# A change to a kernel

A Trainium2 kernel in Tile. Each change is traced through the code before it is run; then its result is given, and at the end why.

## The inputs

From the reference program:

~~~python
D_MODEL = 1024
BATCH = 1
SEQ = 512
DEPTH = 2
GRID_W = 64
CTX_LEN = 256
N_HEADS = 8
N_KV_HEADS = 2
HEAD_DIM = 64
Q_GROUP = N_HEADS // N_KV_HEADS
WINDOW = 128
ATTN_BLOCK = 128
ROPE_THETA = 10000.0
D_SSM = D_MODEL // 2
SSM_GROUP = 16
N_SSM_GROUPS = D_SSM // SSM_GROUP
SSM_STATE = 64
N_EXPERT_GROUPS = 4
EXPERTS_PER_GROUP = 8
N_EXPERTS = N_EXPERT_GROUPS * EXPERTS_PER_GROUP
TOP_K = 2
D_EXPERT = D_MODEL // 2
MOE_BLOCK = 128
Q_W = N_HEADS * HEAD_DIM
KV_W = N_KV_HEADS * HEAD_DIM
D_IN = Q_W + 2 * KV_W + D_SSM + 2 * D_MODEL
EPS = 1e-6
NEG_INF = -1e30
F32 = jnp.float32
kernel_name = 'hybrid_s5_swa_hmoe_prefix'
_drawn_inputs = setup_inputs
def setup_inputs(seed: int = 0) -> dict:
    key = jax.random.key(seed)
    ks = iter(jax.random.split(key, 40))
    nrm = lambda shape: jax.random.normal(next(ks), shape, F32)
    L2 = (DEPTH, 2, N_SSM_GROUPS)
    return {
        'x': nrm((BATCH, SEQ, D_MODEL)),
        'c': nrm((BATCH, D_MODEL)),
        'ctx': nrm((BATCH, CTX_LEN, D_MODEL)),
        'c_ctx': nrm((D_MODEL,)),
        'w_mod': nrm((DEPTH, D_MODEL, 6 * D_MODEL)) * (0.5 * D_MODEL ** -0.5),
        'b_mod': nrm((DEPTH, 6 * D_MODEL)) * 0.01,
        'g_norm1': 1.0 + 0.01 * nrm((DEPTH, D_MODEL)),
        'g_norm2': 1.0 + 0.01 * nrm((DEPTH, D_MODEL)),
        'w_in': nrm((DEPTH, D_MODEL, D_IN)) * D_MODEL ** -0.5,
        'attn_sink': 0.1 * nrm((DEPTH, N_HEADS)),
        'ssm_lam_re': -0.5 + 0.01 * nrm(L2 + (SSM_STATE,)),
        'ssm_lam_im': jnp.pi * jnp.arange(SSM_STATE, dtype=F32) + 0.01 * nrm(L2 + (SSM_STATE,)),
        'ssm_log_dt': jax.random.uniform(next(ks), L2, F32, minval=math.log(1e-3), maxval=math.log(1e-1)),
        'ssm_b_re': nrm(L2 + (SSM_STATE, SSM_GROUP)) * (2 * SSM_GROUP) ** -0.5,
        'ssm_b_im': nrm(L2 + (SSM_STATE, SSM_GROUP)) * (2 * SSM_GROUP) ** -0.5,
        'ssm_c_re': nrm(L2 + (SSM_GROUP, SSM_STATE)) * SSM_STATE ** -0.5,
        'ssm_c_im': nrm(L2 + (SSM_GROUP, SSM_STATE)) * SSM_STATE ** -0.5,
        'ssm_d': nrm((DEPTH, D_SSM)),
        'w_glu': nrm((DEPTH, D_SSM, D_SSM)) * D_SSM ** -0.5,
        'w_br_attn': nrm((DEPTH, Q_W, D_MODEL)) * Q_W ** -0.5,
        'w_br_ssm': nrm((DEPTH, D_SSM, D_MODEL)) * D_SSM ** -0.5,
        'w_out': nrm((DEPTH, D_MODEL, D_MODEL)) * D_MODEL ** -0.5,
        'w_router_group': nrm((DEPTH, D_MODEL, N_EXPERT_GROUPS)) * D_MODEL ** -0.5,
        'w_router_expert': nrm((DEPTH, D_MODEL, N_EXPERTS)) * D_MODEL ** -0.5,
        'w_exp_gate': nrm((DEPTH, N_EXPERTS, D_MODEL, D_EXPERT)) * D_MODEL ** -0.5,
        'w_exp_up': nrm((DEPTH, N_EXPERTS, D_MODEL, D_EXPERT)) * D_MODEL ** -0.5,
        'w_exp_down': nrm((DEPTH, N_EXPERTS, D_EXPERT, D_MODEL)) * D_EXPERT ** -0.5,
        'g_final': 1.0 + 0.01 * nrm((D_MODEL,)),
    }
def setup_inputs(seed=0):
    import zlib
    import numpy as np
    out = dict(_drawn_inputs(seed))
    spreads = {}
    factors = {'b_mod': 3.569,
     'g_norm1': 8.0,
     'g_norm2': 4.457,
     'attn_sink': 8.0,
     'ssm_lam_re': 8.0,
     'ssm_lam_im': 3.062,
     'ssm_log_dt': 3.433,
     'ssm_b_re': 3.676,
     'ssm_b_im': 3.594,
     'ssm_c_re': 3.769,
     'ssm_c_im': 4.125,
     'g_final': 6.238}
    for name, (base, spread) in spreads.items():
        noise = np.random.default_rng([zlib.crc32(name.encode()), seed]).standard_normal(out[name].shape)
        drawn = base * np.exp(spread * noise) if base else spread * noise
        out[name] = __import__('jax').numpy.asarray(drawn.astype(out[name].dtype))
    for name, factor in factors.items():
        out[name] = (out[name] * factor).astype(out[name].dtype)
    return out
~~~

## The kernel

This version passes the check below. Parts that the changes do not touch are left out, as marked.

~~~python
import math
from contextlib import ExitStack
import concourse.bass as bass
import concourse.tile as tile
from concourse import mybir
from concourse.bass import ds
F32 = mybir.dt.float32
F32R = mybir.dt.float32r
BF = mybir.dt.bfloat16
I32 = mybir.dt.int32
AF = mybir.ActivationFunctionType
OP = mybir.AluOpType
AX = mybir.AxisListType
ET = mybir.EngineType
D = 1024
S_LAT = 512
S_CTX = 256
NT = 6
DEPTH = 2
DIN = 3328
E_N = 32
DE = 512
CAP = 64
NB_MAX = 24
TWO_PI = 2.0 * math.pi
MAGIC = 12582912.0
EPS = 1e-6
C_ID = 0
C_J = 128
C_M01 = 256
C_EM = 384
C_EA = 401
C_R8 = 418
C_I64 = 426
C_EB = 490
C_TOK = 522
C_I24 = 538
C_ID16 = 562
C_K = 578
C_LT = 578
C_MP = 706
C_MN = 834
C_N = 962
O_U, O_K, O_V, O_Q, O_GS, O_GA = 0, 512, 640, 768, 1280, 2304
# ... lines 45 to 76 left out
def rope_table(np):
    f = 10000.0 ** (-np.arange(16, dtype=np.float64) / 16)
    t = np.arange(S_LAT)
    o = np.zeros((2, 2, 2, 2, 16, S_LAT), np.float32)
    for rc, pos in enumerate((t // 64, t % 64)):
        a = f[:, None] * pos[None, :]
        o[0, :, rc, :] = np.cos(a)
        o[1, :, rc, 0] = -np.sin(a)
        o[1, :, rc, 1] = np.sin(a)
    return o.reshape(2, 128, S_LAT).transpose(1, 0, 2)
def dap(ap, off, dims):
    return bass.AP(tensor=ap.tensor, offset=ap.offset + off, ap=[list(x) for x in dims])
N_MAIN, N_MT, N_MW, N_TEMP, N_LOW, N_FB = 24, 8, 6, 8, 7, 4
def weave(*lists):
    items = []
    for n, lst in enumerate(lists):
        for i, f in enumerate(lst):
            items.append(((i + 0.5) / len(lst), n, i, f))
    for _, _, _, f in sorted(items, key=lambda t: t[:3]):
        f()
class K:
    def __init__(self, es, tc, d, dbg=None):
# ... lines 99 to 101 left out
        self.last_wm = {}
        self.xw = 0
        ent = es.enter_context
        self.const = ent(tc.tile_pool(name="const", bufs=1))
        self.main = ent(tc.tile_pool(name="main", bufs=1))
        self.temp = ent(tc.tile_pool(name="temp", bufs=N_TEMP))
        self.low = ent(tc.tile_pool(name="low", bufs=N_LOW))
        self.sm = ent(tc.tile_pool(name="sm", bufs=1))
        self.dram = ent(tc.tile_pool(name="scr", bufs=1, space=bass.MemoryType.DRAM))
        self.psum = ent(tc.tile_pool(name="ps", bufs=1, space=bass.MemoryType.PSUM))
    def m4(self, shape, name, dt=F32):
        return self.main.tile(shape, dt, tag="m4", name=name, bufs=N_MAIN)
    def mt(self, shape, name, dt=F32):
        return self.main.tile(shape, dt, tag="mt", name=name, bufs=N_MT)
    def mw(self, shape, name, dt=F32):
        return self.main.tile(shape, dt, tag="mw", name=name, bufs=N_MW)
    def t4(self, shape, name, dt=F32):
        return self.temp.tile(shape, dt, tag="t4", name=name)
    def s2k(self, shape, name, dt=F32):
        return self.low.tile(shape, dt, tag="s2k", name=name)
    def b1(self, name):
        return self.psum.tile([128, 512], F32, tag="b1", name=name, bufs=2)
    def a1(self, name):
        return self.psum.tile([128, 512], F32, tag="a1", name=name, bufs=2)
    def s2(self, name):
        return self.psum.tile([128, 1024], F32, tag="s2", name=name, bufs=2)
    def dma(self, out, in_):
        return self.nc.sync.dma_start(out, in_)
    def st(self, out, in_):
        return self.nc.scalar.dma_start(out, in_)
    def copy(self, out, in_):
        self.flip ^= 1
        if self.flip:
            return self.nc.vector.tensor_copy(out, in_)
        return self.nc.scalar.activation(out, in_, AF.Copy)
    def tap(self, name, ap):
        if name in self.dbg:
            self.nc.sync.dma_start(self.dbg[name], ap)
    def split(self, x, hi, lo, eng=None, scale=1.0):
        self.nc.scalar.activation(hi, x, AF.Copy, scale=scale)
        if scale != 1.0:
            self.nc.vector.scalar_tensor_tensor(lo, x, scale, hi.bitcast(F32), op0=OP.mult, op1=OP.subtract)
        else:
            (eng or self.nc.gpsimd).tensor_sub(lo, x, hi.bitcast(F32))
    def w3(self, src, shape, name, eng=None):
        raw = self.mw(shape, name)
        self.dma(raw, src)
        hi = self.mw(shape, name + "h", F32R)
        lo = self.mw(shape, name + "l", F32R)
        self.split(raw, hi, lo, eng)
        return hi, lo
    def w3h(self, src, name, eng=None):
        raw = self.s2k([128, 4, 128], name)
        self.dma(raw, src)
        w = self.mw([128, 2, 4, 128], name + "s", F32R)
        self.split(raw, w[:, 0], w[:, 1], eng)
        return w[:, 0], w[:, 1]
    def mm3(self, ps, w, x, start, stop):
        (wh, wl), (xh, xl) = w, x
        mm = self.nc.tensor.matmul
        mm(ps, wh, xh, start=start, stop=False)
        mm(ps, wh, xl, start=False, stop=False)
        mm(ps, wl, xh, start=False, stop=stop)
    def setup(self):
        nc, d = self.nc, self.d
        self.cT = self.const.tile([128, 8, 2], F32, name="cT")
        self.dma(self.cT, d["cc"])
        self.c = self.const.tile([128, C_K], F32, name="ctab")
# ... lines 170 to 173 left out
        self.bfc = self.const.tile([128, 4, 128], BF, name="bfc")
# ... lines 175 to 177 left out
        self.onesb = self.const.tile([128, 128], BF, name="onesb")
        nc.vector.memset(self.onesb, 1.0)
        self.cst = self.const.tile([128, 2], F32, name="cst")
        nc.vector.memset(self.cst[:, 0:1], EPS)
        nc.vector.memset(self.cst[:, 1:2], math.pi / 2)
        cs = self.const.tile([128, 8, 2], F32, name="cs")
        nc.scalar.activation(cs, self.cT, AF.Silu)
        self.ccT = self.const.tile([128, 8, 32], F32, name="ccT")
        nc.vector.tensor_copy(self.ccT.rearrange("p k (a r) -> p k a r", r=2),
                              cs[:, :, None, :].to_broadcast([128, 8, 16, 2]))
        self.zer = self.const.tile([128, 8], F32, name="zer")
        nc.vector.memset(self.zer, 0.0)
        self.xo = self.dram.tile([NT * 128, D], F32, name="xo")
    def mod(self, l):
        nc, d = self.nc, self.d
        w = d["w_mod"][l].rearrange("(p k) n -> p k n", k=8)
        md = self.dram.tile([2, 6144], F32, name=f"md{l}")
# ... lines 195 to 211 left out
            def begin(i=i, st=st, p0=p0):
                st["b"] = self.s2k([128, 512], "brow")
                for q in range(4):
                    self.dma(st["b"][32 * q:32 * q + 32],
                             dap(d["b_mod"], l * 6144 + (i * 4 + q) * 512, [[0, 32], [1, 512]]))
                if i != 1:
                    st["g"] = self.s2k([128, 512], "grow")
                    for q in range(2):
                        self.dma(st["g"][p0 + 32 * q:p0 + 32 * q + 32],
                                 dap(d["g_norm1" if i == 0 else "g_norm2"], l * D + q * 512, [[0, 32], [1, 512]]))
            def end(i=i, st=st, p0=p0):
                if "b" not in st:
                    begin(i, st, p0)
                brow, gr = st["b"], st.get("g")
                row = self.s2k([128, 512], "modrow")
                nc.vector.tensor_add(row, st["ps"][:, :512], brow)
                if i != 1:
                    nc.vector.scalar_tensor_tensor(row[p0:p0 + 64], row[p0:p0 + 64], 1.0, gr[p0:p0 + 64],
                                                   op0=OP.add, op1=OP.mult)
                for q in range(4):
                    (nc.gpsimd.dma_start if l == 0 and i == 0 else self.st)(dap(md, (i * 4 + q) * 512, [[6144, 2], [1, 512]]), row[32 * q:32 * q + 2])
            rounds.append(([begin] if l == 0 and i == 0 else []) + [lambda kk=kk, part=part: part(kk) for kk in range(4)] + [end])
        return rounds, md
    def vload(self, t, md, r, v, act=False):
        (self.nc.gpsimd.dma_start if act else self.dma)(t, dap(md, r * 6144 + v * D, [[0, 128], [1, D]]))
        return t
    def vrow(self, md, r, v, name, al=None, act=False):
        return self.vload((al or self.m4)([128, D], name), md, r, v, act)
    def rstd(self, xt, st=None):
        nc = self.nc
        st = st if st is not None else self.sm.tile([128, 2], F32, tag="rstd", name="rstd", bufs=4)
        junk = self.s2k([128, D], "junk", BF)
        nc.scalar.activation(junk, xt, AF.Square, accum_out=st[:, 0:1])
        nc.scalar.activation(st[:, 1:2], st[:, 0:1], AF.Sqrt, scale=1.0 / D, bias=self.cst[:, 0:1])
        nc.vector.reciprocal(st[:, 1:2], st[:, 1:2])
        return st[:, 1:2]
    def norm_mod(self, xt, out, G, SH, rs=None, eng=None):
        nc = self.nc
        nc.vector.scalar_tensor_tensor(out, xt, self.rstd(xt) if rs is None else rs, G, op0=OP.mult, op1=OP.mult)
        (eng or nc.vector).tensor_add(out, out, SH)
    def alloc_hT(self):
        self.hl = [[self.m4([128, 2, 512], "hTl" + "hl"[i], F32R) for _ in range(4)] for i in range(2)]
        self.hc = [[self.m4([128, 4, 256], "hTc" + "hl"[i], F32R) for _ in range(2)] for i in range(2)]
# ... lines 255 to 274 left out
    def xl(self, k):
        return self.hl[0][k // 2][:, k % 2], self.hl[1][k // 2][:, k % 2]
    def xc(self, k):
        return self.hc[0][k // 4][:, k % 4], self.hc[1][k // 4][:, k % 4]
    def win(self, l, c0, name, eng=None):
        return self.w3(self.d["w_in"][l].rearrange("(k p) n -> p k n", p=128)[:, :, c0:c0 + 128], [128, 8, 128], name,
                       eng=eng)
    def gemm(self, w, lat=True, ctx=True, name="pg"):
        wh, wl = w
        pl = pc = None
        if lat:
            pl = self.b1(name + "l")
            for k in range(8):
                self.mm3(pl, (wh[:, k], wl[:, k]), self.xl(k), k == 0, k == 7)
        if ctx:
            pc = self.b1(name + "c")
            for k in range(8):
                self.mm3(pc[:, :256], (wh[:, k], wl[:, k]), self.xc(k), k == 0, k == 7)
        return pl, pc
    def u_tile(self, l, m):
        nc = self.nc
        pl, pc = self.gemm(self.win(l, O_U + m * 128, "wu"), name="pu")
        ut = self.t4([128, 8, 128], "ut")
        nc.vector.tensor_copy(ut[:, :, 32:96], pl.rearrange("p (c s) -> p s c", s=8))
        cv = pc[:, :256].rearrange("p (c s) -> p s c", s=8)
        nc.scalar.activation(ut[:, :, 0:32], cv, AF.Copy)
        nc.scalar.activation(ut[:, :, 96:128], cv, AF.Copy)
        for s in range(8):
            self.dma(dap(self.ud, s * 16 * 4096 + m * 8 * 128, [[128, 8], [4096, 16], [1, 128]]), ut[:, s])
    def rope(self, out, ps):
        nc = self.nc
        raw = self.s2k([128, 512], "rraw")
        nc.scalar.activation(raw, ps, AF.Copy)
        sw = self.s2k([128, 512], "rsw")
        nc.vector.stream_shuffle(sw, raw, [(i + 16) % 32 for i in range(32)])
        nc.gpsimd.tensor_mul(sw, sw, self.rt[:, 1])
        nc.vector.tensor_mul(out, ps, self.rt[:, 0])
        nc.vector.tensor_add(out, out, sw)
    def k_tile(self, l):
        pl, pc = self.gemm(self.win(l, O_K, "wk"), name="pk")
        self.kT = self.m4([128, 768], "kT")
        self.copy(self.kT[:, :256], pc[:, :256])
        self.rope(self.kT[:, 256:], pl)
    def v_tile(self, l):
        nc = self.nc
        pl, pc = self.gemm(self.win(l, O_V, "wv"), name="pv")
        vT = self.t4([128, 768], "vT")
        self.copy(vT[:, :256], pc[:, :256])
        self.copy(vT[:, 256:], pl)
        self.v = self.m4([128, NT, 128], "v")
        for t0, n in ((0, 2), (2, 4)):
            ps = self.a1("pvt")
            for t in range(n):
                nc.tensor.transpose(ps[:, t * 128:t * 128 + 128], vT[:, (t0 + t) * 128:(t0 + t + 1) * 128], self.ident)
            self.copy(self.v[:, t0:t0 + n], ps[:, :n * 128].rearrange("p (t e) -> p t e", t=n))
    def q_tile(self, l, g, ctx_out):
        if g % 2 == 0:
            self.ql.append(self.m4([128, 2, 512], "qTl"))
        pl, pc = self.gemm(self.win(l, O_Q + g * 128, "wq"), ctx=ctx_out, name="pq")
        if ctx_out:
            self.copy(self.qc[:, g], pc[:, :256])
        self.rope(self.ql[g // 2][:, g % 2], pl)
    def attn_prep(self, l, ctx_out):
        nc = self.nc
        sink = self.sm.tile([128, 8], F32, tag="sink", name="sink")
        self.dma(sink, dap(self.d["attn_sink"], l * 8, [[0, 128], [1, 8]]))
        self.nsink = self.sm.tile([128, 8], F32, tag="nsink", name="nsink")
        nc.vector.tensor_scalar(self.nsink, sink, -1.0, None, op0=OP.mult)
    def attn_alloc(self, ctx_out):
        self.al = [self.m4([128, 2, 512], "al") for _ in range(2)]
        self.ac = self.m4([128, 4, 256], "ac") if ctx_out else None
    def attn_part(self, T, gh):
# ... lines 347 to 365 left out
        st = self.sm.tile([128, 5, 2, 2], F32, tag="ast", name="ast", bufs=2)
        P = {}
# ... lines 368 to 400 left out
        for i, kt in enumerate(keys):
# ... lines 402 to 406 left out
            PT = self.s2k([128, 512], "PT")
# ... lines 408 to 417 left out
    def ssm_prep(self, l, s, par=None):
        nc, d = self.nc, self.d
        V = nc.vector
        sm = self.sm
        tab = self.t4([128, 24, 32], "stab")
        used = []
        def t32(name):
            used.append(name)
            return tab[:, len(used) - 1]
        if par is None:
            par = sm.tile([128, 3, 32], F32, tag="spar", name="spar")
# ... lines 429 to 448 left out
        V.tensor_scalar(r, r, math.pi, -math.pi, op0=OP.min, op1=OP.max)
        rt = t32("srt")
        V.tensor_scalar(rt, r, 1.0 / TWO_PI, None, op0=OP.mult)
        e1, ex, p, msk = t32("se1"), t32("sex"), t32("sp"), sm.tile([128, 32], mybir.dt.uint32, tag="smsk", name="smsk")
        xc = t32("sxc")
# ... lines 454 to 490 left out
        b = self.t4([128, 32, 17], "spb")
        V.tensor_mul(a, rt[:, :, None].to_broadcast([128, 32, 17]),
                     self.c[:, None, C_EA:C_EA + 17].to_broadcast([128, 32, 17]))
        V.tensor_scalar(b, a, MAGIC, MAGIC, op0=OP.add, op1=OP.subtract)
        V.tensor_sub(a, a, b)
        keep = sm.tile([128, 2, 32], F32, tag="skeep", name="skeep")
# ... lines 497 to 521 left out
        dd = sm.tile([128, 8], F32, tag="sdd", name="sdd")
        self.dma(dd, d["ssd"][l])
        kd = self.dram.tile([32, 16, 240], F32, name=f"kd{l}")
        yd = self.dram.tile([128, 32 * 96], F32, name=f"yd{l}")
        kf = self.dram.tile([128, 4096], F32, name=f"kf{l}")
# ... lines 527 to 530 left out
        def P(ri):
            return pw[:, ri, g0:g0 + 4, o:o + 8, None].to_broadcast(sh)
        def M(ri):
            return BC[r][:, ri, g0:g0 + 4, None, :].to_broadcast(sh)
# ... lines 535 to 543 left out
    def ssm_W(self, s, b, E, t4=False):
        W = (self.t4 if t4 else self.mt)([128, 2, 4, 8, 16], "sW")
        self.outer(s, W, b * 4, 0, 1, False, E)
        s["W"][b] = W
    def ssm_mats(self, l, s, b):
        nc = self.nc
        V, G = nc.vector, nc.gpsimd
        g0 = b * 4
        UD = self.m4([128, 2, 4, 128], "UD")
# ... lines 553 to 567 left out
        CA = self.mt([128, 2, 4, 8, 16], "sCA")
        self.outer(s, CA, g0, 8, 0, True, V)
        s["mats"][b] = dict(CA=CA, rot=rot, U=UD[:, 0], D0=UD[:, 1], Kf=Kf)
    def ssm_win(self, s, b):
        nc = self.nc
        W = s["W"].pop(b)
        Win = self.mt([128, 2, 4, 128], "sWin")
        for ri in range(2):
            pt = self.a1("pWt")
            for g in range(4):
                nc.tensor.transpose(pt[:, g * 128:g * 128 + 128], W[:, ri, g].rearrange("p s m -> p (s m)"), self.ident)
            self.copy(Win[:, ri], pt.rearrange("p (g c) -> p g c", g=4))
        s["mats"][b]["Win"] = Win
    def ssm_kern(self, l, s, c):
        nc = self.nc
        V = nc.vector
# ... lines 584 to 586 left out
        for dr in range(2):
            r0 = dr * 64
            for gq in range(2):
                W = s["W"][2 * c + gq]
# ... lines 591 to 604 left out
        tk = self.sm.tile([128, 2, 16], F32, tag="tk", name="tk")
# ... lines 606 to 613 left out
    def ssm_kern1(self, l, s, c):
        g0 = c * 8
        kd = s["kd"]
        KT = self.t4([128, 8, 128], "KT")
        for t in range(8):
            self.dma(KT[t * 16:t * 16 + 16], dap(kd, g0 * 3840 + (7 - t) * 16, [[240, 16], [3840, 8], [1, 128]]))
        s["KT"] = KT
    def ssm_kern2(self, l, s, c):
        nc = self.nc
        g0 = c * 8
        KT = s["KT"]
        Kf = self.t4([128, 8, 128], "Kfs")
        for hf in range(2):
            pt = self.a1("pKt")
            for g in range(4):
                nc.tensor.transpose(pt[:, g * 128:g * 128 + 128], KT[:, hf * 4 + g], self.ident)
            self.copy(Kf[:, hf * 4:hf * 4 + 4], pt.rearrange("p (g c) -> p g c", g=4))
        self.st(dap(s["kf"], g0 * 128, [[4096, 128], [1, 1024]]), Kf.rearrange("p g c -> p (g c)"))
    def ssm_pre(self, l, par=None):
        s = {}
        prep = self.ssm_prep(l, s, par)
        out = [[lambda: next(prep, None)] for _ in range(5)]
        for c in range(4):
            out.append([lambda c=c: self.ssm_W(s, 2 * c, self.nc.vector, l),
                        lambda c=c: self.ssm_W(s, 2 * c + 1, self.nc.gpsimd, l),
                        lambda c=c: self.ssm_kern(l, s, c)])
            out.append([lambda c=c: self.ssm_kern1(l, s, c)])
            out.append([lambda c=c: self.ssm_kern2(l, s, c)])
        return s, out
    def ssm_in(self, l, s, b, ctx_out):
        nc = self.nc
        V, G = nc.vector, nc.gpsimd
        ncol = 96 if ctx_out else 64
        m = s["mats"][b]
        U = m["U"]
# ... lines 649 to 653 left out
        pvv = pv.rearrange("p (r c) -> p r c", r=2)
        def rt(ri):
            return m["rot"][:, ri].rearrange("p g c -> p (g c)")
        T1 = self.t4([128, 2, 512], "T1")
        T2 = self.t4([128, 2, 512], "T2")
        V.tensor_mul(T1, pvv, rt(0)[:, None, :].to_broadcast([128, 2, 512]))
        V.tensor_mul(T2, pvv, rt(1)[:, None, :].to_broadcast([128, 2, 512]))
        V.tensor_add(T1[:, 0], T1[:, 0], T2[:, 1])
        V.tensor_sub(T1[:, 1], T1[:, 1], T2[:, 0])
        Z = T1
        ZS = self.t4([128, 2, 512], "ZS")
# ... lines 665 to 674 left out
        def rx(ri):
            return m["rot"][:, None, ri, :, 32:32 + ncol].to_broadcast([128, 2, 4, ncol])
# ... lines 677 to 683 left out
    def ssm_out(self, l, s, b, ctx_out):
# ... lines 685 to 688 left out
        X, U, CA = m["X"], m["U"], m["CA"]
        py = self.a1("py")
# ... lines 691 to 695 left out
        Y = self.s2k([128, 4, ncol], "sY")
# ... lines 697 to 736 left out
    def halves(self, xl, xc, name, scale):
        out = []
        for x in list(xl) + ([xc] if xc is not None else []):
            hi, lo = self.mt(list(x.shape), name + "h", F32R), self.mt(list(x.shape), name + "l", F32R)
            self.split(x, hi, lo, self.nc.vector, scale)
            out.append((hi, lo))
        return out
    def gate_tile(self, l, m, which, ctx_out, eng=None):
        nc = self.nc
        pl, pc = self.gemm(self.win(l, (O_GS, O_GA)[which] + m * 128, "wg", eng), True, ctx_out, name="pg")
        for ps, n, o in ((pl, 512, 0), (pc, 256, 512)):
            if ps is not None:
                g = self.s2k([128, 512], "gs")
                nc.scalar.activation(g[:, :n], ps[:, :n], AF.Tanh, scale=0.5)
                self.st(self.gd[which][m, :, o:o + n], g[:, :n])
# ... lines 752 to 770 left out
    def merged_split(self, T):
        hi, lo = self.mw([128, 8, 128], "mlh", F32R), self.mw([128, 8, 128], "mll", F32R)
        if T < 2:
            src = [(self.mc[i][:, :, T * 128:T * 128 + 128], 4) for i in range(2)]
        else:
            src = [(self.ml[i][:, :, (T - 2) * 128:(T - 1) * 128], 2) for i in range(4)]
        k = 0
        for x, n in src:
            self.split(x, hi[:, k:k + n], lo[:, k:k + n], self.nc.vector, 0.5)
            k += n
        return hi, lo
    def load_wo(self, l, k):
        src = self.d["w_out"][l].rearrange("(k p) n -> p k n", p=128)
        hi, lo = self.m4([128, D], "woh", F32R), self.m4([128, D], "wol", F32R)
        for n in range(2):
            cs = slice(n * 512, n * 512 + 512)
            raw = self.s2k([128, 512], "wor")
            self.dma(raw, src[:, k, cs])
            self.split(raw, hi[:, cs], lo[:, cs], self.nc.vector if k % 2 else None)
        return hi, lo
    def out_tile(self, l, i, T, rows, lg, h2d, xt):
        nc = self.nc
        gt1, G2, sh2 = rows
        ps = self.s2("pwo")
        mg = self.merged_split(T)
        for k in range(8):
            st = (mg[0][:, k], mg[1][:, k])
            for n in range(2):
                cs = slice(n * 512, n * 512 + 512)
                wh, wl = self.wo[k]
                self.mm3(ps[:, cs], st, (wh[:, cs], wl[:, cs]), k == 0, k == 7)
        t = self.t4([128, D], "yt")
        nc.vector.tensor_mul(t, ps, gt1)
        nc.vector.tensor_add(xt, xt, t)
        h2 = t
        self.norm_mod(xt, h2, G2, sh2)
        nc.gpsimd.dma_start(h2d[i * 128 + 1:i * 128 + 129], h2)
        hT = self.t4([128, 8, 128], "h2T")
        for hf in range(2):
            pt = self.a1("ph2")
            for k in range(4):
                kk = hf * 4 + k
                nc.tensor.transpose(pt[:, k * 128:k * 128 + 128], h2[:, kk * 128:kk * 128 + 128], self.ident)
            self.copy(hT[:, hf * 4:hf * 4 + 4], pt.rearrange("p (k c) -> p k c", k=4))
        pl = self.a1("plg")
        for k in range(8):
            nc.tensor.matmul(pl[:, :36], hT[:, k], self.wr[:, k], start=(k == 0), stop=(k == 7))
        nc.vector.tensor_copy(lg[:, i], pl[:, :36])
    def route(self, l, lg, nt):
        nc = self.nc
        V = nc.vector
        sm = self.sm
        work = []
        def carve(n):
            if not work or work[-1][1] + n > 1024:
                work.append([self.t4([128, 1024], "rwork"), 0])
            t, o = work[-1]
            work[-1][1] = o + n
            return t[:, o:o + n]
        def tl(name, w):
            n = nt
            for x in w:
                n *= x
            a = carve(n)
            if len(w) == 1:
                return a.rearrange("p (t a) -> p t a", t=nt)
            return a.rearrange("p (t a b) -> p t a b", t=nt, a=w[0])
        L = lg[:, :nt]
        gl, le = L[:, :, 0:4], L[:, :, 4:36]
        r8 = self.c[:, C_R8:C_R8 + 8]
        def first_max(vals, n, name):
            mx = tl(name + "m", [1])
            V.tensor_reduce(mx, vals, axis=AX.X, op=OP.max)
            eq = tl(name + "e", [n])
            V.tensor_tensor(eq, vals, mx.to_broadcast([128, nt, n]), op=OP.is_equal)
            V.tensor_mul(eq, eq, r8[:, None, :n].to_broadcast([128, nt, n]))
            mk = tl(name + "k", [1])
            V.tensor_reduce(mk, eq, axis=AX.X, op=OP.max)
            oh = tl(name + "o", [n])
            V.tensor_tensor(oh, eq, mk.to_broadcast([128, nt, n]), op=OP.is_equal)
            return mx, oh
        mg, ohg = first_max(gl, 4, "rg")
        eg = tl("reg", [4])
        V.tensor_sub(eg, gl, mg.to_broadcast([128, nt, 4]))
        nc.scalar.activation(eg, eg, AF.Exp)
        sg = tl("rsg", [1])
        V.tensor_reduce(sg, eg, axis=AX.X, op=OP.add)
        gp = tl("rgp", [1])
        V.reciprocal(gp, sg)
        pr = tl("rpr", [4, 8])
        V.tensor_mul(pr.rearrange("p t g e -> p (t g) e"), le.rearrange("p t (g e) -> p t g e", g=4),
                     ohg[:, :, :, None].to_broadcast([128, nt, 4, 8]))
        sel = tl("rsel", [8])
        V.tensor_reduce(sel, pr.rearrange("p t g e -> p t e g"), axis=AX.X, op=OP.add)
        m1, oh1 = first_max(sel, 8, "r1")
        sel2 = tl("rsel2", [8])
        V.scalar_tensor_tensor(sel2, oh1, -1e30, sel, op0=OP.mult, op1=OP.add)
        m2, oh2 = first_max(sel2, 8, "r2")
        ex = tl("rex", [1])
        V.tensor_sub(ex, m2, m1)
        nc.scalar.activation(ex, ex, AF.Exp)
        w = sm.tile([128, nt, 2], F32, tag="rw", name="rw")
        rd = tl("rrd", [1])
        V.tensor_scalar(rd, ex, 1.0, None, op0=OP.add)
        V.reciprocal(rd, rd)
        V.tensor_mul(w[:, :, 0:1], gp, rd)
        V.tensor_mul(w[:, :, 1:2], w[:, :, 0:1], ex)
        OH = carve(2 * nt * 32).rearrange("p (k t e) -> p k t e", k=2, t=nt)
        for k, oh in enumerate((oh1, oh2)):
            V.tensor_mul(OH[:, k].rearrange("p t (g e) -> p t g e", g=4),
                         ohg[:, :, :, None].to_broadcast([128, nt, 4, 8]),
                         oh[:, :, None, :].to_broadcast([128, nt, 4, 8]))
        A = sm.tile([128, nt, 32], BF, tag="rA", name="rA")
        V.tensor_add(A, OH[:, 0], OH[:, 1])
        pc = self.b1("prk")
        n32 = nt * 32
        Af = A.rearrange("p t e -> p (t e)")
        nc.tensor.matmul(pc[:, :n32], self.bfc[:, 3], Af, start=True, stop=True, skip_group_check=True)
        nc.tensor.matmul(pc[:, 256:256 + n32], self.onesb, Af, start=True, stop=True, skip_group_check=True)
        tot = tl("rtot", [32])
        V.tensor_copy(tot, pc[:, 256:256 + n32].rearrange("p (t e) -> p t e", e=32))
        base = carve((nt + 1) * 32).rearrange("p (t e) -> p t e", e=32)
        V.memset(base[:, 0], 0.0)
        for i in range(nt):
            V.tensor_add(base[:, i + 1], base[:, i], tot[:, i])
        rank = tl("rrank", [32])
        V.tensor_add(rank, pc[:, :n32].rearrange("p (t e) -> p t e", e=32), base[:, :nt])
        cnt = base[:, nt]
        nb = carve(32)
        V.tensor_scalar(nb, cnt, 1.0 / CAP, 1.0 / (2 * CAP) - 0.5 - 1.0 / CAP, op0=OP.mult, op1=OP.add)
        V.tensor_scalar(nb, nb, MAGIC, MAGIC, op0=OP.add, op1=OP.subtract)
        V.tensor_scalar(nb, nb, 0.0, None, op0=OP.max)
        one = carve(32)
        V.memset(one, 1.0)
        inc = carve(32)
        V.tensor_tensor_scan(inc, one, nb, 0.0, op0=OP.mult, op1=OP.add)
        db = carve(32)
        V.tensor_sub(db, inc, nb)
        V.tensor_scalar(db, db, float(CAP), float(E_N * CAP - CAP), op0=OP.mult, op1=OP.add)
        eb = self.c[:, C_EB:C_EB + 32]
        V.tensor_sub(db, db, eb)
        q = sm.tile([128, 3, 2, nt], F32, tag="rq", name="rq")
        for i, src in enumerate((rank, eb[:, None, :].to_broadcast([128, nt, 32]),
                                 db[:, None, :].to_broadcast([128, nt, 32]))):
            for k in range(2):
                tmp = tl("rtmp", [32])
                V.tensor_mul(tmp, OH[:, k], src)
                V.tensor_reduce(q[:, i, k], tmp, axis=AX.X, op=OP.add)
        ov = sm.tile([128, 2, nt], F32, tag="rov", name="rov")
        V.tensor_scalar(ov, q[:, 0], float(CAP), None, op0=OP.is_ge)
        V.tensor_mul(ov, ov, q[:, 2])
        V.tensor_add(ov, ov, q[:, 1])
        slot = sm.tile([128, 2, nt], F32, tag="rslot", name="rslot")
        V.tensor_add(slot, ov, q[:, 0])
        pi = self.b1("pidx")
        R = self.t4([128, 2, nt, 64], "rR")
        for k in range(2):
            for t in range(nt):
                V.tensor_scalar(R[:, k, t], self.c[:, C_I64:C_I64 + 64], q[:, 0, k, t:t + 1], None, op0=OP.is_equal)
                TK = sm.tile([128, 32], F32, tag="rTK", name="rTK", bufs=2)
                V.tensor_scalar(TK, OH[:, k, t], self.c[:, C_TOK + t:C_TOK + t + 1], None, op0=OP.mult)
                tv = TK.rearrange("p (a h) -> p h a", h=2)
                for hf in range(2):
                    nc.tensor.matmul(pi[hf * 64:hf * 64 + 64, 0:16], R[:, k, t], tv[:, hf],
                                     start=(k == 0 and t == 0), stop=(k == 1 and t == nt - 1))
        idx = sm.tile([128, 16], I32, tag="ridx", name="ridx")
        V.tensor_copy(idx, pi[:, 0:16])
        pw = self.b1("pwsl")
        for k in range(2):
            for t in range(nt):
                TK = sm.tile([128, 32], F32, tag="rTK", name="rWK", bufs=2)
                V.tensor_scalar(TK, OH[:, k, t], w[:, t, k:k + 1], None, op0=OP.mult)
                tv = TK.rearrange("p (a h) -> p h a", h=2)
                for hf in range(2):
                    nc.tensor.matmul(pw[hf * 64:hf * 64 + 64, 0:16], R[:, k, t], tv[:, hf],
                                     start=(k == 0 and t == 0), stop=(k == 1 and t == nt - 1))
        wsl = sm.tile([128, 16], F32, tag="rwsl", name="rwsl")
        V.tensor_copy(wsl, pw[:, 0:16])
        srow = []
        for k in range(2):
            sr = self.mt([128, nt * 128], "srow")
            for t0 in range(0, nt, 4):
                n = min(4, nt - t0)
                ps = self.a1("psr")
                for t in range(n):
                    nc.tensor.transpose(ps[:, t * 128:t * 128 + 128],
                                        slot[:, k, t0 + t:t0 + t + 1].to_broadcast([128, 128]), self.ident)
                V.tensor_scalar(sr[:, t0 * 128:(t0 + n) * 128], ps[:, :n * 128], 1.0, None, op0=OP.add)
            srow.append(sr)
        cmp = self.t4([1, NB_MAX, 32], "rcmp")
        V.tensor_tensor(cmp, inc[0:1, None, :].to_broadcast([1, NB_MAX, 32]),
                        self.c[0:1, C_I24:C_I24 + NB_MAX, None].to_broadcast([1, NB_MAX, 32]), op=OP.is_le)
        bef = sm.tile([1, NB_MAX + 1], F32, tag="rbef", name="rbef")
        V.tensor_reduce(bef[:, :NB_MAX], cmp, axis=AX.X, op=OP.add)
        V.tensor_scalar(bef[:, :NB_MAX], bef[:, :NB_MAX], 31.0, None, op0=OP.min)
        V.tensor_copy(bef[:, NB_MAX:], inc[0:1, 31:32])
        befi = sm.tile([1, NB_MAX + 1], I32, tag="rbefi", name="rbefi")
        V.tensor_copy(befi, bef)
        return dict(w=w, slot=slot, wsl=wsl, srow=srow, idx=idx, befi=befi)
    def pair_w(self, l, es):
        d = self.d
        W = [[[], [], []] for _ in es]
        out = []
        def load(lst, nm, e, per, q):
            w = d[nm][l][ds(e, 1)].rearrange("a (k p) f -> p (a k) f", p=128)
            self.xw = (self.xw + 1) % 5
            t = (self.mw if self.xw == 0 else self.m4)([128, per, 1024 // per], "xw")
            self.dma(t, w[:, q * per:(q + 1) * per])
            lst.append(t)
        for i, nms, per in ((0, ("w_exp_gate", "w_exp_up"), 2), (2, ("w_exp_down",), 1)):
            for j, e in enumerate(es):
                for q in range(4):
                    for n, nm in enumerate(nms):
                        out.append(lambda lst=W[j][i + n], nm=nm, e=e, per=per, q=q: load(lst, nm, e, per, q))
        return W, out
    def start_w(self, l):
        self.W, self.loads = [], []
        for pr in range(16):
            W, ld = self.pair_w(l, (pr * 2, pr * 2 + 1))
            self.W.append(W)
            self.loads += ld
        self.loaded = 0
    def load_to(self, n):
        while self.loaded < min(n, len(self.loads)):
            self.loads[self.loaded]()
            self.loaded += 1
    def expert_h(self, W, xT, col):
        nc = self.nc
        wg, wu, _ = W
        pg = self.b1("pgu")
        for k in range(8):
            for i, ws in enumerate((wg, wu)):
                for hf in range(2):
                    nc.tensor.matmul(pg[hf * 64:hf * 64 + 64, i * 256:i * 256 + 256], xT[:, k, col:col + 64],
                                     ws[k // 2][:, k % 2, hf * 256:hf * 256 + 256],
                                     start=(k == 0 and i == 0), stop=(k == 7), skip_group_check=True)
        sg = self.s2k([128, 256], "esg")
        nc.scalar.activation(sg, pg[:, :256], AF.Silu)
        hm = self.s2k([128, 256], "ehm")
        nc.vector.tensor_mul(hm, pg[:, 256:512], sg)
        pt = self.a1("pht")
        for j in range(2):
            nc.tensor.transpose(pt[:, j * 128:j * 128 + 128], hm[:, j * 128:j * 128 + 128], self.ident)
        hT = self.s2k([128, 2, 2, 64], "ehT")
        nc.vector.tensor_copy(hT, pt[:, :256].rearrange("p (j h s) -> p j h s", j=2, h=2))
        return hT
    def pair_y(self, W, hT, wsl):
        nc = self.nc
        n = len(W) * 64
        py = self.s2("pye")
        for f in range(4):
            for hf in range(2):
                for e in range(len(W)):
                    nc.tensor.matmul(py[e * 64:e * 64 + 64, hf * 512:hf * 512 + 512], hT[e][:, f % 2, f // 2],
                                     W[e][2][f][:, 0, hf * 512:hf * 512 + 512], start=(f == 0), stop=(f == 3))
        yh, yl = self.t4([n, D], "yh", F32R), self.t4([n, D], "yl", F32R)
        nc.scalar.activation(yh, py[:n], AF.Copy, scale=wsl)
        nc.vector.scalar_tensor_tensor(yl, py[:n], wsl, yh.bitcast(F32), op0=OP.mult, op1=OP.subtract)
        return yh, yl
    def scatter(self, y, rt, val, eng):
        nc = self.nc
        n = y[0].shape[0]
        nt = len(self.x)
        RT = self.t4([n, nt * 128], "RT", F32R)
        nc.vector.tensor_scalar(RT, rt["srow"][0][:n], val, None, op0=OP.is_equal)
        nc.vector.scalar_tensor_tensor(RT, rt["srow"][1][:n], val, RT.bitcast(F32), op0=OP.is_equal, op1=OP.add)
        for i in range(nt):
            ps = self.s2("pacc")
            for hf in range(2):
                for j in range(2):
                    nc.tensor.matmul(ps[:, hf * 512:hf * 512 + 512], RT[:, i * 128:i * 128 + 128],
                                     y[j][:, hf * 512:hf * 512 + 512], start=(j == 0), stop=(j == 1))
            t = self.t4([128, D], "gy")
            nc.vector.tensor_mul(t, ps, self.gt2[i > 3])
            eng.tensor_add(self.x[i], self.x[i], t)
    def moe(self, l, h2d, rt, nt, look, between, late):
        nc = self.nc
        W = self.W
        todo = None
        for pr in range(16):
            self.load_to(pr * 24 + look)
            xg = self.t4([128, D], "xg")
            nc.gpsimd.indirect_dma_start(out=xg, out_offset=None, in_=h2d,
                                         in_offset=bass.IndirectOffsetOnAxis(ap=rt["idx"][:, pr:pr + 1], axis=0))
            xT = self.t4([128, 8, 128], "xT")
            for hf in range(2):
                pt = self.a1("pxT")
                for k in range(4):
                    kk = hf * 4 + k
                    nc.tensor.transpose(pt[:, k * 128:k * 128 + 128], xg[:, kk * 128:kk * 128 + 128], self.ident)
                self.copy(xT[:, hf * 4:hf * 4 + 4], pt.rearrange("p (k c) -> p k c", k=4))
            hT = [self.expert_h(W[pr][0], xT, 0)]
            self.load_to(pr * 24 + 8 + look)
            if todo:
                self.scatter(*todo)
            hT.append(self.expert_h(W[pr][1], xT, 64))
            self.load_to(pr * 24 + 16 + look)
            y = self.pair_y(W[pr], hT, rt["wsl"][:, pr:pr + 1])
            todo = (y, rt, self.c[:, C_TOK + pr:C_TOK + pr + 1], nc.vector if pr == 15 else nc.gpsimd)
            for f in between.get(pr, []):
                f()
        late()
        self.scatter(*todo)
        self.overflow(l, h2d, rt, nt)
    def overflow(self, l, h2d, rt, nt):
        nc, tc = self.nc, self.tc
        ctr = self.sm.tile([128, 1], F32, tag="octr", name="octr")
        nc.vector.memset(ctr, float(E_N * CAP))
        nblk = nc.values_load(rt["befi"][0:1, NB_MAX:NB_MAX + 1], min_val=0, max_val=NB_MAX)
        with tc.For_i(0, nblk, 1) as ib:
            ev = nc.values_load(rt["befi"][0:1, ds(ib, 1)], engines=(ET.SP,), min_val=0, max_val=E_N - 1)
            W, ld = self.pair_w(l, (ev,))
            for f in ld:
                f()
            rel = self.sm.tile([128, 2, nt], F32, tag="orel", name="orel")
            nc.vector.tensor_scalar(rel, rt["slot"], ctr[:, 0:1], None, op0=OP.subtract)
            val = self.sm.tile([64, 1], F32, tag="oval", name="oval")
            nc.vector.tensor_add(val, ctr[0:64], self.c[0:64, C_TOK:C_TOK + 1])
            nc.vector.tensor_scalar(ctr, ctr, float(CAP), None, op0=OP.add)
            pi = self.b1("poi")
            for k in range(2):
                for t in range(nt):
                    R = self.sm.tile([128, 64], F32, tag="rR", name="oR", bufs=1)
                    nc.vector.tensor_scalar(R, self.c[:, C_I64:C_I64 + 64], rel[:, k, t:t + 1], None, op0=OP.is_equal)
                    tw = self.sm.tile([128, 2], F32, tag="rtw", name="otw", bufs=2)
                    nc.vector.tensor_copy(tw[:, 0:1], self.c[:, C_TOK + t:C_TOK + t + 1])
                    nc.vector.tensor_copy(tw[:, 1:2], rt["w"][:, t, k:k + 1])
                    nc.tensor.matmul(pi[0:64, 0:2], R, tw, start=(k == 0 and t == 0), stop=(k == 1 and t == nt - 1))
            oi = self.sm.tile([64, 1], I32, tag="oidx", name="oidx")
            nc.vector.tensor_copy(oi, pi[0:64, 0:1])
            ow = self.sm.tile([64, 1], F32, tag="ow", name="ow")
            nc.vector.tensor_copy(ow, pi[0:64, 1:2])
            xg = self.t4([64, D], "oxg")
            nc.gpsimd.indirect_dma_start(out=xg, out_offset=None, in_=h2d,
                                         in_offset=bass.IndirectOffsetOnAxis(ap=oi[:, 0:1], axis=0))
            xT = self.t4([128, 8, 64], "oxT")
            pt = self.b1("poxT")
            for k in range(8):
                nc.tensor.transpose(pt[:, k * 64:k * 64 + 64], xg[:, k * 128:k * 128 + 128], self.ident[0:64, 0:64])
            nc.vector.tensor_copy(xT, pt.rearrange("p (k c) -> p k c", k=8))
            y = self.pair_y(W, [self.expert_h(W[0], xT, 0)], ow[:, 0:1])
            self.scatter(y, rt, val[:, 0:1], nc.vector)
    def xin(self, l, T):
        if l:
            return self.xo[T * 128:T * 128 + 128]
        if T < 2:
            return self.d["ctx"][T * 128:T * 128 + 128]
        return self.d["x"][(T - 2) * 128:(T - 1) * 128]
    def mixer(self, l, s, fill3, kern):
        ctx_out = l < DEPTH - 1
        self.gd = [self.dram.tile([8, 128, 768], F32, name=f"gd{l}_{i}") for i in range(2)]
        self.rt = self.m4([128, 2, 512], "rtab")
        self.dma(self.rt, self.d["rope"])
        self.attn_prep(l, ctx_out)
        self.ql = []
        if ctx_out:
            self.qc = self.m4([128, 4, 256], "qTc")
        dense = [lambda: self.k_tile(l), lambda: self.v_tile(l)]
        dense += [lambda g=g: self.q_tile(l, g, ctx_out) for g in range(4)]
        dense += [lambda m=m: self.gate_tile(l, m, 0, ctx_out) for m in range(8)]
        nf = len(fill3) * N_FB // 5
        ssm = []
        for b in range(8):
            ssm.append(lambda b=b: self.ssm_in(l, s, b, ctx_out))
            if b % 2 == 0:
                ssm += kern[b // 2 * 5:b // 2 * 5 + 5]
            if b < 7:
                ssm.append(lambda b=b: self.ssm_mats(l, s, b + 1))
                ssm.append(lambda b=b: self.ssm_win(s, b + 1))
            ssm.append(lambda b=b: self.ssm_out(l, s, b, ctx_out))
        self.ssm_mats(l, s, 0)
        self.ssm_win(s, 0)
        weave(ssm, dense, fill3[:nf])
        att = [lambda: self.attn_alloc(ctx_out)]
        att += [lambda T=T, gh=gh: self.attn_part(T, gh)
                for T in ([0, 1] if ctx_out else []) + [2, 3, 4, 5] for gh in range(2)]
        h = {}
        def half(w):
            h[w] = self.halves(*((self.sr, self.src if ctx_out else None) if w == 0 else (self.al, self.ac)), "sa"[w], (0.5, 1.0)[w])
        dense = [lambda: self.z_split(s, ctx_out)] + [lambda m=m: self.glu_tile(l, s, m, ctx_out) for m in range(4)]
        dense += [lambda: half(0)] + [lambda m=m: self.br_tile(l, m, 0, h[0], ctx_out) for m in range(8)]
        dense += [lambda m=m: self.gate_tile(l, m, 1, ctx_out, self.nc.vector if m % 2 else None) for m in range(8)]
        weave(att, dense)
        half(1)
        self.wo = []
        weave([lambda m=m: self.br_tile(l, m, 1, h[1], ctx_out, self.nc.vector) for m in range(8)], fill3[nf:],
              [lambda k=k: self.wo.append(self.load_wo(l, k)) for k in range(8)])
    def run(self):
        nc, d = self.nc, self.d
        self.setup()
        par = self.sm.tile([128, 3, 32], F32, tag="spar", name="spar")
        self.dma(par, d["lam"][0])
        s, pre = self.ssm_pre(0, par)
        pre = [f for fs in pre for f in fs]
        for _ in range(5):
            pre.pop(0)()
        r0, md = self.mod(0)
        for f in r0[0]:
            f()
        order = [2, 3, 4, 5, 0, 1]
        gate = self.last_wm[5][0:1, 0, 0:1]
        xs = {T: self.m4([128, D], "x0") for T in order}
        for T in order:
            nc.vector.tensor_copy(xs[T][0:1, 0:1], gate)
        for T in order:
            self.dma(xs[T], self.xin(0, T))
        rows = {c: (self.vrow(md, int(c), 1, "G1", self.mt, True), self.vrow(md, int(c), 0, "SH1", self.mt, True))
                for c in (False, True)}
        rs = self.sm.tile([128, NT, 36], F32, tag="lg", name="rs6")
        rs = {T: self.rstd(xs[T], rs[:, T, 0:2]) for T in order}
        self.alloc_hT()
        for T in order:
            self.norm1_tile(T, xs[T], rows, rs[T], eng=nc.gpsimd if T % 2 else None)
        for l in range(DEPTH):
            last = l == DEPTH - 1
            tiles = [2, 3, 4, 5] if last else [2, 3, 4, 5, 0, 1]
            nt = len(tiles)
            fill = []
            if not last:
                fill = r0[1] + r0[2]
                r1, md1 = self.mod(1)
                for r in r1:
                    fill += r
            self.ud = self.dram.tile([128, 4096], F32, name=f"ud{l}")
            us = [lambda m=m: self.u_tile(l, m) for m in range(4)]
            if l == 0:
                weave(us, pre[:5])
                pre = pre[5:]
            else:
                weave(us)
            self.mixer(l, s, fill, [] if l else pre)
            self.tap(f"mg{l}", self.ml[0])
            self.wr = self.sm.tile([128, 8, 36], F32, tag="wr", name="wr")
            self.dma(self.wr, d["w_rt"][l].rearrange("(k p) n -> p k n", p=128))
            h2d = self.dram.tile([nt * 128 + 1, D], F32, name=f"h2d{l}")
            self.st(h2d[0:1].rearrange("a (p c) -> p (a c)", p=128), self.zer)
            lg = self.sm.tile([128, NT, 36], F32, tag="lg", name="lg")
            xs = {T: self.mt([128, D], "xt") for T in tiles}
            for T in tiles:
                self.dma(xs[T], self.xin(l, T))
            for i, T in enumerate(tiles):
                if i in (0, 4):
                    rows = tuple(self.vrow(md, int(T < 2), v, f"row{v}") for v in (2, 4, 3))
                self.out_tile(l, i, T, rows, lg, h2d, xs[T])
            self.x = [xs[T] for T in tiles]
            self.gt2 = [self.vrow(md, c, 5, "gt2") for c in range(1 if last else 2)]
            self.start_w(l)
            self.load_to(28)
            rt = self.route(l, lg, nt)
            self.tap(f"idx{l}", rt["idx"])
            between = {}
            if not last:
                s1, pre = self.ssm_pre(1)
                for i in range(5):
                    between[i + 1] = pre[i]
                for i in range(12):
                    between.setdefault(6 + i // 3 * 2 + i % 3, []).extend(pre[5 + i])
            wh = {}
            def late(last=last, md1=None if last else md1, wh=wh):
                if last:
                    wh["gf"] = self.m4([128, D], "gf")
                    self.dma(wh["gf"], dap(d["g_final"], 0, [[0, 128], [1, D]]))
                else:
                    wh["rows"] = {c: (self.vrow(md1, int(c), 1, "G1"), self.vrow(md1, int(c), 0, "SH1"))
                                  for c in (False, True)}
            self.moe(l, h2d, rt, nt, 28 if last else 24, between, late)
            if not last:
                md = md1
                s = s1
                self.alloc_hT()
            for i, T in enumerate(tiles):
                xt = self.x[i]
                if last:
                    o = self.t4([128, D], "o")
                    nc.vector.scalar_tensor_tensor(o, xt, self.rstd(xt), wh["gf"], op0=OP.mult, op1=OP.mult)
                    self.dma(d["out"][(T - 2) * 128:(T - 1) * 128], o)
                else:
                    self.dma(self.xo[T * 128:T * 128 + 128], xt)
                    self.norm1_tile(T, xt, wh["rows"], eng=nc.gpsimd)
def kernel_body(tc, d, dbg=None, layers=DEPTH):
    with ExitStack() as es:
        K(es, tc, d, dbg).run()
def prepare(inputs):
    import numpy as np
    a = {n: np.asarray(v) for n, v in inputs.items()}
    o = {}
    o["const"] = constants(np)
    o["x"] = a["x"].reshape(S_LAT, D)
    o["ctx"] = a["ctx"].reshape(S_CTX, D)
    o["cc"] = np.stack([a["c"].reshape(128, 8), a["c_ctx"].reshape(128, 8)], axis=-1)
    for n in ("w_mod", "b_mod", "g_norm1", "g_norm2", "attn_sink", "w_glu", "w_br_ssm", "w_out",
              "w_exp_gate", "w_exp_up", "w_exp_down", "g_final"):
        o[n] = a[n]
    o["rope"] = rope_table(np)
    wi = a["w_in"]
    q = wi[:, :, :512].reshape(DEPTH, D, 2, 4, 64).transpose(0, 1, 3, 2, 4).reshape(DEPTH, D, 512)
    o["w_in"] = np.concatenate([wi[:, :, 768:1280], wi[:, :, 512:768], q, wi[:, :, 2304:], wi[:, :, 1280:2304]], axis=2)
    o["w_br_attn"] = a["w_br_attn"].reshape(DEPTH, 2, 4, 64, D).transpose(0, 2, 1, 3, 4).reshape(DEPTH, 512, D)
    o["w_rt"] = np.concatenate([a["w_router_group"], a["w_router_expert"]], axis=-1)
    def gp(t):
        return t.transpose(0, 1, 3, 2).reshape(DEPTH, 128, 32)
    ldt = np.broadcast_to(a["ssm_log_dt"][:, :, None, :], (DEPTH, 2, 64, 32)).reshape(DEPTH, 128, 32)
    o["lam"] = np.stack([gp(a["ssm_lam_re"]), gp(a["ssm_lam_im"]), ldt], axis=2)
    bs = [a[n].transpose(0, 1, 3, 2, 4).reshape(DEPTH, 128, 32, 16) for n in ("ssm_b_re", "ssm_b_im")]
    cs = [a[n].transpose(0, 1, 4, 2, 3).reshape(DEPTH, 128, 32, 16) for n in ("ssm_c_re", "ssm_c_im")]
    o["bc"] = np.stack(cs + bs, axis=2)
    dm = a["ssm_d"].reshape(DEPTH, 8, 4, 16)
    o["ssd"] = np.concatenate([dm, dm], axis=3).transpose(0, 2, 3, 1).reshape(DEPTH, 128, 8)
    return {n: np.ascontiguousarray(v) for n, v in o.items()}
def kernel(**inputs):
    import concourse.bacc as _bacc
    import concourse.tile as _tile
    from concourse import mybir as _mybir
    from concourse.bass_utils import run_bass_kernel_spmd as _run
    nc = _bacc.Bacc("TRN2", target_bir_lowering=False, num_devices=1)
    arrays, d = {}, {}
    for name, a in prepare(inputs).items():
        arrays[f"in_{name}_dram"] = a
        d[name] = nc.dram_tensor(f"in_{name}_dram", a.shape, _mybir.dt.from_np(a.dtype), kind="ExternalInput").ap()
    d["out"] = nc.dram_tensor("out_0_dram", (S_LAT, D), F32, kind="ExternalOutput").ap()
    with _tile.TileContext(nc, schedule_with_timeline_sim=True) as tc:
        kernel_body(tc, d)
    r = _run(nc, [arrays], core_ids=[0])
    return r.results[0]["out_0_dram"].reshape(1, S_LAT, D)
~~~

## The check

Each version is built for the chip and then run in the instruction-level simulator with its race detector on. The run must end, and the outputs must be finite and agree with the reference within bounds. A version can fail by a data race, a semaphore race, a deadlock, NaN or inf, wrong values, a read of memory that it has not written, or a refusal by the build. The simulator fills memory that was never written with NaN and refuses most reads of bytes that still belong to an earlier tile. Tile gives a tile its slot at its first write; tiles of one tag take their slots in the order in which the code first writes them, while other ready work may be reordered; a deadlock over slots is found when the kernel is built. The race detector takes semaphore waits and drains, with what follows from them, as order. Queue order serves between TensorE's matmuls and transposes, except in the row-tile case below; on another engine it does not order a compute instruction's write after an earlier compute instruction's read, whatever the distance. It also counts as data races, when nothing orders them, two engines on one PSUM bank and 32-partition quadrant, reads included; two matmuls from different row tiles of one tiling mode into one bank and quadrant; and two Pool instructions in which different Q7 cores both read or both write the same 16 partitions, the cores being counted from each operand's start partition. A wait on an engine's compute instruction covers its earlier compute instructions. Most reads of SBUF or PSUM bytes last written under another tensor's name are refused, padding included.

## Change 1, to the kernel above

~~~diff
--- before.py
+++ after.py
@@ -1047,11 +1047,15 @@
         nc = self.nc
         W = self.W
         todo = None
-        for pr in range(16):
-            self.load_to(pr * 24 + look)
+        def gather(pr):
             xg = self.t4([128, D], "xg")
             nc.gpsimd.indirect_dma_start(out=xg, out_offset=None, in_=h2d,
                                          in_offset=bass.IndirectOffsetOnAxis(ap=rt["idx"][:, pr:pr + 1], axis=0))
+            return xg
+        for pr in range(16):
+            self.load_to(pr * 24 + look)
+            if pr == 0:
+                xg = gather(0)
             xT = self.t4([128, 8, 128], "xT")
             for hf in range(2):
                 pt = self.a1("pxT")
@@ -1059,6 +1063,8 @@
                     kk = hf * 4 + k
                     nc.tensor.transpose(pt[:, k * 128:k * 128 + 128], xg[:, kk * 128:kk * 128 + 128], self.ident)
                 self.copy(xT[:, hf * 4:hf * 4 + 4], pt.rearrange("p (k c) -> p k c", k=4))
+            if pr < 15:
+                xg = gather(pr + 1)
             hT = [self.expert_h(W[pr][0], xT, 0)]
             self.load_to(pr * 24 + 8 + look)
             if todo:
@@ -1070,8 +1076,8 @@
             for f in between.get(pr, []):
                 f()
         late()
+        self.overflow(l, h2d, rt, nt)
         self.scatter(*todo)
-        self.overflow(l, h2d, rt, nt)
     def overflow(self, l, h2d, rt, nt):
         nc, tc = self.nc, self.tc
         ctr = self.sm.tile([128, 1], F32, tag="octr", name="octr")
@@ -1215,7 +1221,7 @@
             self.x = [xs[T] for T in tiles]
             self.gt2 = [self.vrow(md, c, 5, "gt2") for c in range(1 if last else 2)]
             self.start_w(l)
-            self.load_to(28)
+            self.load_to(27)
             rt = self.route(l, lg, nt)
             self.tap(f"idx{l}", rt["idx"])
             between = {}
~~~

### Trace

1. Hunks in order.
 - `moe`, first hunk: the gather becomes a closure `gather(pr)`. It allocates `xg` (tag `t4`, 8 slots, 4 KiB each) and reads `h2d` and `rt["idx"][:, pr:pr+1]`. It is called at the loop top only for pr 0.
 - Second hunk: `xg = gather(pr + 1)` comes after the transposes and copies of pr, for pr < 15.
 - Third hunk: `self.overflow(...)` now precedes the last `self.scatter(*todo)`. This touches `yh`/`yl` (t4), `self.x`, `s2` PSUM and `srow`.
 - Fourth hunk: `load_to(28)` becomes `load_to(27)`, moving one `xw` load (m4 or mw).

2. Does each trip transpose the right rows? At pr 0, `gather(0)` fills xg, the eight transposes read it, then the name is rebound to `gather(1)`. Trip 7 transposes gather(7) and issues gather(8). Trip 14 issues gather(15); trip 15 transposes it and issues none. Columns used are 0..15 of a [128,16] `idx`. The closure's parameter `pr` shadows the loop variable, so no late binding arises. Closed by `ap=rt["idx"][:, pr:pr + 1]`.

3. Are the gathered bytes written in time? All of `idx` comes from `V.tensor_copy(idx, pi[:, 0:16])` in `route`, before `moe`. `h2d` is filled in `out_tile`, and its row 0 by `self.st(h2d[0:1]...)`. Nothing in `moe` writes either. An earlier gather reads the same completed data, and Tile tracks the DRAM tile. The indirect DMA stays on GpSimd, the engine the Trainium skill's DMA page assigns to indirect transfers.

4. t4 slots: can the tile held early starve the pool? Order of first writes is xg0, xT0, xg1, yh0, yl0; then xT1, xg2, RT, six gy, yh1, yl1. While `scatter(*todo)` of trip 1 runs, the live tiles are xg2, xT1, yh0, yl0, RT and one gy: six. Before the change there were five, since xg1 had been transposed already. Eight slots suffice for the loop alone.

5. Would rotation rather than a free pool matter? `tab` in `ssm_prep` spans `between[2]` to `between[5]`, far more than eight t4 tiles, so slots are taken as they fall free. This makes the live count the test.

6. Add the `between` work in layer 0. With `tab` held, the scatter of trips 3..5 has seven live. KT spans trips 7 to 8: `ssm_kern1` writes it and `ssm_kern2` reads it, again seven. In `between[8]`, KT, Kfs, xg9, yh8 and yl8 make five. In `between[6]`, `ssm_W(..., l)` with l = 1 takes two t4 W tiles, plus xg7, yh6, yl6: five before the inner tiles. Whether W is replaced before `ssm_win`, and how many t4 tiles `ssm_prep`, `outer` and `ssm_kern` hold, lies in omitted lines. What is printed stays within eight. The printed `a` and `b` add at most two inside a prep piece: tab, a, b, xg, yh, yl are six. A pair carried across pieces would reach nine, but no printed line shows one.

7. Gather on the Pool queue: can it wait for something behind it? Its slot comes from an earlier tile's release, such as a gy consumed by an earlier `eng.tensor_add`. Those instructions precede it in code order, so no cycle closes.

8. Overflow ahead of the last scatter: `todo` keeps yh15 and yl15 alive through `For_i`. Six slots remain. One trip writes oxg, oxT, yh, yl, RT and six gy (four in layer 1). At `pair_y` only oxg/oxT remnants plus yh, yl are live; at the scatter yh, yl, RT and gy are live. Four plus two held is six, even with one more gy seven. No deadlock on this count.

9. Does the loop destroy data the later scatter needs? `srow` is only read. The loop's `val` is its own `oval` tile, while `todo` carries `self.c[:, C_TOK + 15]`, a constant. `gt2` is only read. No ring slot of y15 can be reissued before its last reader. With nblk = 0 the scatter still follows, outside the loop.

10. Values: both scatters do `eng.tensor_add(self.x[i], self.x[i], t)`. Swapping the addends changes fp32 rounding only. Layer 0's outgoing `xo` and `norm1_tile`, and layer 1's `rstd`, follow `self.moe`, so they see both. The todo engine at pr 15 is `nc.vector`, as in the overflow, and Tile orders the read-modify-write on x.

11. PSUM: `pacc` and `pye` share tag `s2` with two slots; each pye is consumed by `yh`/`yl` before the next needs its slot. Todo holds SBUF tiles only, so the loop has both slots.

12. `load_to(27)`: in layer 1, `load_to(0 + 28)` issues load 27 at trip 0. In layer 0, look is 24, so it is issued by `load_to(0 + 8 + 24)`, reaching 32. Expert 0 gate/up are loads 0..7 and expert 1 are 8..15; the first pair's down tiles are 16..23. All are present before use. The `xw` counter advances in the same sequence, and `route` allocates no m4 or mw tile, so tag order holds.

13. Weighing: every printed read has its producer. The riskiest access is the early `xg` write competing for t4 slots beside `ssm_pre`; printed counts peak at seven of eight, closed by `N_TEMP` = 8, with omitted prep lines the remaining doubt. Should that fail, it would be a slot deadlock at build. The forecast is a pass.

Verdict before the run: it passes the check (chance of passing: 77 in 100).

### Result

The version deadlocked.

~~~text
DeadlockException: Deadlock detected!
Tile octr_17477 (needed by I-17478, InstMemset from kernel.py::1084) is waiting for a slot of tag 'octr' (without tag= or offset=, a tile's tag is its name) of pool 'sm' (bufs=1); all of that tag's slots are held by octr_10104.
Tile sW_10871 (needed by I-10873, InstTensorTensor from kernel.py::537) is waiting for a slot of tag 'mt' of pool 'main' (bufs=8); all of that tag's slots are held by srow_6202, srow_6213, xt_5380, xt_5381, xt_5382, xt_5383, xt_5384, xt_5385.
Tile oxg_10248 (needed by I-10120, BassTileLoopBlock from kernel.py::1086) is waiting for a slot of tag 't4' of pool 'temp' (bufs=8); only 2 of that tag's slots are held (by yh_10092, yl_10093), but this control-flow block can't start until as many are free as its body uses.
If the tiles on a line above must be live at the same time, raise bufs= for their tag or give some of them another tag.
  line 1297, in kernel: with _tile.TileContext(nc, schedule_with_timeline_sim=True) as tc:
~~~

## Trying a fix

The third message line names the fault: the For_i block I-10120 (line 1086), whose first t4 tile is oxg_10248, waits for free t4 slots while yh_10092 and yl_10093 are held. Those are layer 0's last pair, carried in todo; the change put their reader, `self.scatter(*todo)`, behind the loop. Six of eight slots are free, so the block needs more. Its body names eleven t4 tiles: oxg, oxT, yh, yl, RT and six gy. Step 8 counted live tiles inside the body, but the block asks for its slots before starting. The octr and sW lines are layer 1 work queued behind. A repair must read yh and yl before the loop. Restoring those two calls' order does that; another tag would only move the held pair.

~~~diff
--- before.py
+++ after.py
@@ -1077,6 +1077,6 @@
                 f()
         late()
+        self.scatter(*todo)
         self.overflow(l, h2d, rt, nt)
-        self.scatter(*todo)
     def overflow(self, l, h2d, rt, nt):
         nc, tc = self.nc, self.tc
~~~

With the last scatter first, yh and yl are released before For_i, and no xg is outstanding since trip 15 gathers nothing, so all eight t4 slots can come free. The early gather and `load_to(27)` stay. The message shows layer 0 holding only two t4 slots at the loop, so its prefetch got through with the ssm_pre pieces. Layer 1 runs no such pieces and scatters four tiles. A hidden fault there is the remaining, small risk. Chance of passing: 92 in 100.

The patched version passed the check.

The run confirms that restoring the scatter's place closes the deadlock, with the early gather and `load_to(27)` kept; it was not run on a chip. The patch cures the fault for the check and gives up the moved overflow. "A repair must read yh and yl before the loop" and "another tag would only move the held pair" overstate: a tag that the body does not use would also free `t4`, space permitting.

## Why change 1 failed

The message's row for `oxg_10248` gives the deciding rule for this block and tag: this control-flow block can't start until as many `t4` slots are free as its whole body uses (likely at most `bufs`). Here it refuses six of `t4`, so the body likely reserves all 8. The readers of the held pair stood behind the block. Before the change `self.scatter(*todo)` came first, so neither `yh` nor `yl` was held across the `For_i`.

On a chip. The build stops while the instructions are being ordered, so no program exists and nothing reaches a chip.

The trace in hindsight. Step 8 is the wrong one: "Four plus two held is six, even with one more gy seven. No deadlock on this count." It saw that `todo` keeps the pair alive and that six slots remain, yet admitted the loop by its momentary live count. That assumed a `For_i` body takes slots one by one like straight code.

Step 5's "This makes the live count the test" speaks of straight code, where it stands; step 8 carried it over to the loop block, whose slots have to be free before it starts.

Step 13 then put the remaining risk in `ssm_pre` beside the early `xg`, the wrong place. The patched version keeps that gather and passes.

To carry over. When a change moves work across a Tile `For_i` or another control-flow block, list the tiles written before the block and still read in it or after it. Subtract those of them that the body does not use from their tag's `bufs` and compare the rest with what the whole body uses of that tag, likely capped at `bufs` (11 tiles on 8 slots pass when all 8 are free), not with its live count at one moment.
